# Two-layer YOCO transformer forward pass with split float32r matmuls

A Trainium2 kernel in Tile, and a series of changes to it. Each change is traced through the code, then its result is given.

The kernel keeps the residual stream feature-major in `hT`, 16 chunks of 128 features by 272 tokens, and streams weight blocks through `wraw` and `wspl`. Activations and weights are split into a high float32r part (ScalarE) and a remainder (VectorE), and `gemm_group` sums three products per chunk in four PSUM accumulators over four `kb` steps. In the first group `load_x` loads the chunks of `hT` as they are needed, and the `after` calls add squares for the norm and load the gate weights. The norm's factor comes from a matmul with `mean_w` followed by Ln, Exp and a Newton step, and is applied when accumulators are evacuated, just after that in the first group, and at the output for the last norm. Semaphores are derived from reads and writes in code order, tags give slots in order of first write, and `behind`, `placed_behind` and `issue_after` add scheduling edges.

## The inputs

The reference program's inputs, by name, type and shape:

~~~text
x: float32 [1, 256, 2048]
meta_tokens: float32 [16, 2048]
norm_attn: float32 [2, 2048]
norm_mlp: float32 [2, 2048]
w_up: float32 [2, 2048, 8192]
w_down: float32 [2, 8192, 2048]
fox_w_in: float32 [1, 2048, 6160]
fox_b_f: float32 [1, 16]
fox_w_o: float32 [1, 2048, 2048]
kv_norm: float32 [2048]
w_kv: float32 [2048, 4096]
sb_w_q: float32 [1, 2048, 2048]
sb_w_o: float32 [1, 2048, 2048]
final_norm: float32 [2048]
~~~

## The kernel

This version passes the check below. Parts that the changes do not touch are left out, as marked.

~~~python
import math
from contextlib import ExitStack
import concourse.bass as bass
import concourse.tile as tile
from concourse import mybir
from concourse._compat import with_exitstack
from concourse.masks import make_identity
F32 = mybir.dt.float32
F32R = mybir.dt.float32r
AF = mybir.ActivationFunctionType
ALU = mybir.AluOpType
AX = mybir.AxisListType
P = 128
D = 2048
NC = D // P
M = 16
S = 256
T = M + S
EPS = 1e-6
BIG = 1.0e30
QSCALE = 1.0 / math.sqrt(P)
N_FF = 4
ROWS = {0: (48, 368), M: (0, 320)}
XROW = 640
G_A0, G_M0, G_KV, G_A1, G_M1, G_FIN = range(6)
@with_exitstack
def yoco_kernel(ctx: ExitStack, tc: tile.TileContext, hT_in, gains, b_f, w_f, w_qkv0, w_o0, w_up, w_dn,
                w_kv, w_q1, w_o1, g_row, out):
    nc = tc.nc
    const = ctx.enter_context(tc.tile_pool(name="const", bufs=1))
    wraw = ctx.enter_context(tc.tile_pool(name="wraw", bufs=4))
    align = ctx.enter_context(tc.tile_pool(name="align", bufs=1))
    wspl = ctx.enter_context(tc.tile_pool(name="wspl", bufs=4))
    xs = ctx.enter_context(tc.tile_pool(name="xs", bufs=2))
    tmp = ctx.enter_context(tc.tile_pool(name="tmp", bufs=2))
    att = ctx.enter_context(tc.tile_pool(name="att", bufs=2))
    pacc = ctx.enter_context(tc.tile_pool(name="pacc", bufs=4, space=bass.MemoryType.PSUM))
    patt = ctx.enter_context(tc.tile_pool(name="patt", bufs=4, space=bass.MemoryType.PSUM))
    nc.scalar.preload_act_table_set("natural_log_exp_and_others")
    hT = const.tile([P, NC, T], F32, name="hT")
    g_sb = const.tile([P, 6, NC], F32, name="g_sb")
    bf_sb = const.tile([NC, 1], F32, name="bf_sb")
    mean_w = const.tile([P, P], F32, name="mean_w")
    nc.vector.memset(mean_w, 1.0 / D)
    idle = patt.tile([P, 512], F32, tag="patt", name="idle")
    for _ in range(9):
        nc.tensor.matmul(idle[:, :P], mean_w, mean_w, start=True, stop=True)
    ident = const.tile([P, P], F32, name="ident")
    make_identity(nc, ident)
    maskA = const.tile([P, 416], F32, name="maskA")
    nc.gpsimd.memset(maskA, 0.0)
    nc.gpsimd.affine_select(out=maskA[:, 0:144], in_=maskA[:, 0:144], compare_op=ALU.is_ge, fill=BIG,
                            base=M, pattern=[[-1, 144]], channel_multiplier=1)
    nc.gpsimd.affine_select(out=maskA[:, 144:416], in_=maskA[:, 144:416], compare_op=ALU.is_ge, fill=BIG,
                            base=M + P, pattern=[[-1, T]], channel_multiplier=1)
    maskM = const.tile([P, 4, 32], F32, name="maskM")
# ... lines 57 to 61 left out
    maskB = const.tile([P, 416], F32, name="maskB")
# ... lines 63 to 67 left out
    goes_on = const.tile([P, 2, 416], F32, name="goes_on")
# ... lines 69 to 71 left out
    maskD = const.tile([P, 8, M], F32, name="maskD")
# ... lines 73 to 77 left out
    pad = align.tile([P, 32], F32, name="pad")
# ... lines 79 to 81 left out
    class Split:
        def __init__(self, label, t0):
            n = T - t0
            self.t0 = t0
            rows = xs.tile([P, NC * XROW + 64], F32R, tag="x", name=f"x_{label}")
            hi, lo = ROWS[t0]
            rows = rows[:, hi:hi + NC * XROW].rearrange("p (c t) -> p c t", c=NC)
            d = lo - hi
            self.hi, self.lo = rows[:, :, :n], rows[:, :, d:d + n]
            if t0:
                self.wide, self.spare = rows[:, :, :n + 6], rows[:, :, d:d + T]
                nc.gpsimd.tensor_copy(rows[:, :, n:n + 6], pad[:, :6].unsqueeze(1).to_broadcast([P, NC, 6]))
    def split_chunk(sp, gi, c):
        g = g_sb[:, gi, c:c + 1]
        nc.scalar.activation(sp.hi[:, c], hT[:, c, sp.t0:], AF.Copy, scale=g)
        nc.vector.scalar_tensor_tensor(out=sp.lo[:, c], in0=hT[:, c, sp.t0:], scalar=g,
                                       in1=sp.hi[:, c].bitcast(F32), op0=ALU.mult, op1=ALU.subtract)
    class Norm:
        def __init__(self, label, t0):
            self.label, self.t0 = label, t0
            self.acc = tmp.tile([P, T], F32, tag="ssq", bufs=1, name=f"ssq_{label}")
        def add(self, c):
            t0 = self.t0
            if c == 0:
                nc.scalar.activation(self.acc[:, t0:], hT[:, c, t0:], AF.Square)
                return
            sq = tmp.tile([P, T], F32, tag="sq", name=f"sq_{self.label}_{c}")
            nc.scalar.activation(sq[:, t0:], hT[:, c, t0:], AF.Square)
            nc.vector.tensor_tensor(out=self.acc[:, t0:], in0=self.acc[:, t0:], in1=sq[:, t0:], op=ALU.add)
        def finish(self):
            n = T - self.t0
            ps = patt.tile([P, 512], F32, tag="patt", name=f"pms_{self.label}")
            nc.tensor.matmul(ps[:, :n], mean_w, self.acc[:, self.t0:], start=True, stop=True)
            a = tmp.tile([P, T], F32, tag="sq", name=f"rs_a_{self.label}")
            y = tmp.tile([P, T], F32, tag="rs_y", bufs=1, name=f"rs_y_{self.label}")
            t = tmp.tile([P, T], F32, tag="sq", name=f"rs_t_{self.label}")
            r = tmp.tile([P, T], F32, tag="rstd", name=f"rstd_{self.label}")
            nc.vector.tensor_scalar(a[:, :n], ps[:, :n], EPS, None, op0=ALU.add)
            nc.scalar.activation(y[:, :n], a[:, :n], AF.Ln)
            nc.scalar.activation(y[:, :n], y[:, :n], AF.Exp, scale=-0.5)
            nc.vector.tensor_tensor(out=t[:, :n], in0=y[:, :n], in1=y[:, :n], op=ALU.mult)
            nc.vector.tensor_tensor(out=t[:, :n], in0=t[:, :n], in1=a[:, :n], op=ALU.mult)
            nc.vector.tensor_scalar(t[:, :n], t[:, :n], -0.5, 1.5, op0=ALU.mult, op1=ALU.add)
            nc.vector.tensor_tensor(out=r[:, self.t0:], in0=y[:, :n], in1=t[:, :n], op=ALU.mult)
            return r
    uid = [0]
    queued, pinned, issued = [], [False], []
    def placed_behind(product, *others):
        for o in others:
            tc.add_manual_dep(product.ins, o.ins.name, mybir.DependencyInfo(mybir.DependencyClass.NoSync,
                                                                            mybir.DependencyReason.DATA))
    def behind(ins, other):
        tc.add_manual_dep(ins.ins, other.name, mybir.DependencyInfo(mybir.DependencyClass.NoSync,
                                                                    mybir.DependencyReason.DATA))
    def gemm_matmul(*args, **kw):
        ins = nc.tensor.matmul(*args, **kw).ins
        if queued and pinned[0]:
            tc.add_manual_dep(ins, queued[0].name, mybir.DependencyInfo(mybir.DependencyClass.NoSync,
                                                                        mybir.DependencyReason.DATA))
        queued[:] = [ins]
        if len(issued) == 192:
            issued.clear()
        issued.append(ins)
    def weights(u, kb, wblk, o1, load_x=None):
        src_w = wblk[kb].rearrange("p (k c) -> p k c", k=4)
        piece = 1 if load_x is not None and kb < 2 else 2
        raws = [wraw.tile([P, 2, 512], F32, tag="raw", name=f"raw_{u}_{kb}_{hf}") for hf in range(2)]
        for k0 in range(0, 4, piece):
            if load_x is not None:
                load_x(range(4 * kb + k0, 4 * kb + k0 + piece))
            if load_x is not None and kb == k0 == 0:
                for c0 in (0, 256):
                    nc.scalar.dma_start(raws[0][:, 0, c0:c0 + 256], src_w[:, 0, c0:c0 + 256])
            else:
                nc.sync.dma_start(raws[k0 // 2][:, k0 % 2:k0 % 2 + piece], src_w[:, k0:k0 + piece])
        parts = []
        for hf in range(2):
            whi, wlo = (wspl.tile([P, 2, 576], F32R, tag=f"w{x}", name=f"w{x}_{u}_{kb}_{hf}") for x in ("hi", "lo"))
            whi, wlo = whi[:, :, o1:o1 + 512], wlo[:, :, o1:o1 + 512]
            boxes = [(o, piece, 0, 512) for o in range(0, 2, piece)]
            if load_x is not None and kb == hf == 0:
                boxes = [(o, 1, c, c + 256) for o in range(2) for c in (0, 256)]
            for o, no, c0, c1 in boxes:
                src = raws[hf][:, o:o + no, c0:c1]
                hp, lp = whi[:, o:o + no, c0:c1], wlo[:, o:o + no, c0:c1]
                on_act = nc.scalar.activation(hp, src, AF.Copy)
                on_dve = nc.vector.tensor_tensor(out=lp, in0=src, in1=hp.bitcast(F32), op=ALU.subtract)
            parts.append((whi, wlo))
        return parts, on_act, on_dve
    def gemm_group(wblk, sp, t0, evac, before={}, after={}, load_x=None, between={}):
        uid[0] += 1
        u = uid[0]
        accs = [pacc.tile([P, 512], F32, tag="acc", name=f"acc_{u}_{m}") for m in range(4)]
        n = T - t0
        for kb in range(4):
            if kb in before:
                before[kb]()
            parts, on_act, on_dve = weights(u, kb, wblk, 16 if t0 else 0, load_x)
            if kb in after:
                with tc.issue_after(on_act.ins), tc.issue_after(on_dve.ins):
                    after[kb]()
            if load_x is not None and kb == 0:
                runs = [([kc], range(4)) for kc in range(4)]
            elif kb == 3 and between and t0:
                runs = [(range(2), range(4))] + [(range(2, 4), [m]) for m in range(4)]
            elif kb in (0, 3):
                runs = [(range(4), [m]) for m in range(4)]
            else:
                runs = [(range(2 * hf, 2 * hf + 2), range(4)) for hf in range(2)]
            pinned[0] = load_x is None
            for kcs, ms in runs:
                pairs = ((0, sp.hi), (0, sp.lo), (1, sp.hi))
                if t0:
                    products = [(kc, m, *pair) for pair in pairs for kc in kcs for m in ms]
                else:
                    products = [(kc, m, *pair) for m in ms for kc in kcs for pair in pairs]
                left = {m: 3 * len(kcs) for m in ms}
                wide = [(0, 0, 0), (1, 0, 1), (2, 1, 1)] if t0 and (u % 4 == 1 or u == 62) else []
                if t0 and 2 in before:
                    wide = wide + [(2, 0, 0), (2, 1, 0)]
                if u == 61:
                    wide = wide + [(3, 2, 0), (3, 2, 1), (3, 3, 1)]
                for kc, m, part, x in products:
                    if len(issued) in between:
                        between[len(issued)]()
                    first, left[m] = kb == kc == 0 and left[m] == 3 * len(kcs), left[m] - 1
                    nw = n
                    if m == (0 if u == 61 else 3) and x is sp.hi and (kb, kc, part) in wide:
                        x, nw = sp.wide, n + 6
                    gemm_matmul(accs[m][:, :nw], parts[kc // 2][part][:, kc % 2, m * P:(m + 1) * P], x[:, 4 * kb + kc],
                                start=first, stop=kb == kc == 3 and left[m] == 0)
                if kb == kcs[-1] == 3:
                    for m in ms:
                        evac(m, accs[m][:, :n])
    def token_group(wblk, sp, done):
        uid[0] += 1
        u = uid[0]
        accs = [pacc.tile([P, 512], F32, tag="acc", name=f"acc_{u}_{b}") for b in range(2)]
# ... lines 220 to 240 left out
    def residual_add(c, acc, t0):
        nc.vector.tensor_tensor(out=hT[:, c, t0:], in0=acc, in1=hT[:, c, t0:], op=ALU.add)
    norm = Norm("a0", 0)
    xa = Split("a0", 0)
    box = {}
    def gate_tiles():
        wf_sb = att.tile([P, NC, NC], F32, tag="v_sb", name="wf_sb")
        wf = att.tile([P, NC, 2 * NC], F32, tag="v_sb", name="wf")
        nc.vector.memset(wf[:, :, NC:], 0.0)
        both = att.tile([P, P], F32, tag="pk", name="both")[:, :32]
        nc.vector.tensor_tensor(out=both, in0=ident[:, :32], in1=ident[:, 32:64], op=ALU.add)
        for i in (2, 3):
            nc.vector.tensor_tensor(out=both, in0=both, in1=ident[:, 32 * i:32 * i + 32], op=ALU.add)
        return wf_sb, wf, both[:, :NC]
    box["wf"] = gate_tiles()
    def load_x(chunks):
        c0, n = chunks[0], len(chunks)
        nc.sync.dma_start(hT[:, c0:c0 + n, :], hT_in[:, c0:c0 + n, :])
        if c0 == 0:
            nc.sync.dma_start(g_sb, gains)
        for c in chunks:
            split_chunk(xa, G_A0, c)
    def first_norm(kb):
        if kb == 1:
            load_gates(*box["wf"])
        for c in range(4 * kb, 4 * kb + 4):
            norm.add(c)
    fq_sb = const.tile([P, 2, NC], F32, name="fq_sb")
    fqm_sb = const.tile([P, 4], F32, name="fqm_sb")
    f_dram = tc.dram_tile([NC, T], F32, name="f_dram")
    p_dram = [tc.dram_tile([4, 32, 4, 192], F32, name=f"p_dram_{i}") for i in range(2)]
    c_dram = tc.dram_tile([4, 32, M], F32, name="c_dram")
    m_dram = tc.dram_tile([2, 4, 32, 4, 32], F32, name="m_dram")
    v_dram = [tc.dram_tile([4, 32, 4, 128], F32, name=f"v_dram_{i}") for i in range(2)]
    def load_gates(wf_sb, wf, both):
        nc.scalar.dma_start(bf_sb, b_f)
        nc.scalar.dma_start(wf_sb, w_f)
        nc.vector.tensor_tensor(out=wf[:, :, :NC], in0=wf_sb, in1=g_sb[:, G_A0, :].unsqueeze(2).to_broadcast([P, NC, NC]), op=ALU.mult)
    def gate_products():
        wf = box["wf"][1]
        pf = box["pf"] = patt.tile([P, 512], F32, tag="patt", name="pf")
        for k in range(NC):
            nc.tensor.matmul(pf[32 * (k % 4):32 * (k % 4) + 32, :T], wf[:, k, :], hT[:, k, :],
                             start=k < 4, stop=k >= NC - 4)
    def forget_gates(rstd):
        parts = tmp.tile([P, T], F32, tag="relu", name="parts")
        nc.vector.tensor_tensor(out=parts, in0=box["pf"][:, :T], in1=rstd, op=ALU.mult)
        pf = patt.tile([P, 512], F32, tag="patt", name="pf_sum")
        nc.tensor.matmul(pf[:NC, :T], box["wf"][2], parts, start=True, stop=True)
        fx = tmp.tile([P, T], F32, tag="relu", name="fx")[:NC]
        fe = tmp.tile([P, T], F32, tag="u2", name="fe")[:NC]
        fc = tmp.tile([P, T], F32, tag="relu", name="fc")[:NC]
        nc.vector.tensor_scalar(fx, pf[:NC, :T], bf_sb, None, op0=ALU.add)
        nc.scalar.activation(fe, fx, AF.Abs)
        nc.scalar.activation(fe, fe, AF.Exp, scale=-1.0)
# ... lines 296 to 299 left out
        pf = patt.tile([P, 512], F32, tag="patt", name="pfq")
        for b in range(2):
            nc.tensor.transpose(pf[:, b * NC:(b + 1) * NC], fc[:, M + b * P:M + (b + 1) * P], ident[:NC, :NC])
        nc.vector.tensor_copy(fq_sb, pf[:, :2 * NC].rearrange("p (b h) -> p b h", b=2))
        nc.scalar.dma_start(f_dram, fc)
        for g in range(4):
            nc.scalar.dma_start(fqm_sb[:, g:g + 1], f_dram[4 * g:4 * g + 4, :32].rearrange("h (t o) -> h t o", o=1))
    def split(hl, src):
        on_act = nc.scalar.activation(hl[:, 0], src, AF.Copy)
        nc.vector.tensor_tensor(out=hl[:, 1], in0=src, in1=hl[:, 0].bitcast(F32), op=ALU.subtract)
        return on_act
    def squares(vT, tag, label):
        t = att.tile([P, 4, 416] if tag == "s" else [P, 2, 2, 256], F32, tag=tag, bufs=1 if tag == "s" else 3, name=f"turned_{label}")
        t = t.rearrange("p h q -> p (h q)" if tag == "s" else "p x i q -> p (x i q)")[:, :1024].rearrange("p (r x) -> p r x", r=2)
        for pr in range(2):
            y = t[:, pr].rearrange("p (c b h i) -> p c b h i", c=4, b=2, h=2)
# ... lines 316 to 319 left out
    def scratch(t, products, queues=(nc.gpsimd, nc.gpsimd)):
        for pr in range(2):
            ins = queues[pr].dma_start(v_dram[pr].rearrange("a j c x -> (a j) (c x)"), t[:, pr])
            behind(ins, products[pr])
    def values_read(t, pr, read, queue=nc.gpsimd):
        ins = queue.dma_start(t[:, pr].rearrange("p (a x) -> p a x", a=4), v_dram[pr].rearrange("a j c x -> (j c) a x"))
        behind(ins, read)
        return ins.ins
    def values_back(t, pr, use, label):
        v0 = att.tile([P, 2, 2, P], F32R, tag="v_sb", name=f"v0_{label}_{pr}")
        v1 = tmp.tile([P, T], F32, tag="u2", name=f"v1_{label}_{pr}")[:, :2 * P].rearrange("p (i d) -> p i d", i=2)
        back = t[:, pr].rearrange("p (a b h i) -> p b h a i", a=4, b=2, h=2)
        behind(split(v0.rearrange("p x h (a i) -> p x h a i", a=4), back[:, 0]), use)
        behind(nc.scalar.copy(v1.rearrange("p h (a i) -> p h a i", a=4), back[:, 1]), use)
        return v0, v1
    def by_parts(out, a, b, start, stop=False):
        for k, (i, j) in enumerate(((0, 0), (0, 1), (1, 0))):
            product = nc.tensor.matmul(out, a[i], b[j], start=start and k == 0, stop=stop and k == 2)
        return product
    def weighted(po, v0, p0, i):
        return by_parts(po[:, i, :], [v0[:, k, i, :] for k in range(2)], [p0[k][i] for k in range(2)], i == 0)
    def packed(src, label):
        n = src.shape[2]
        t = att.tile([P, P], F32, tag="pk", name=f"pk_{label}")[:, :4 * n]
        nc.gpsimd.tensor_copy(t.rearrange("p (h t) -> p h t", h=4), src)
        return t
    def corners(a, b, label):
        t = att.tile([P, P], F32, tag="pk", name=f"pk_{label}")
        for i, src in enumerate((a, b)):
            nc.gpsimd.tensor_copy(t.rearrange("p (h c t) -> p h c t", h=4, c=2)[:, :, i, :], src)
        return t
    def corner_turned(sm, label):
        r = att.tile([P, P], F32, tag="pk", name=f"pkT_{label}")
        nc.vector.transpose(r[P - 32:], sm[P - 32:])
        nc.gpsimd.dma_start(c_dram.rearrange("b i q -> i b q"), r[P - 32:].rearrange("i (b q) -> i b q", b=4)[:, :, 32 - M:])
    def corner_back(label, read=None):
        q = att.tile([P, M], F32, tag="pmq", bufs=1, name=f"pmq_{label}")
# ... lines 357 to 359 left out
        pm_sb = att.tile([P, P], F32, tag="pm_sb", bufs=1, name=f"pm_sb_{label}")
        nc.vector.tensor_tensor(out=pm_sb.rearrange("p (b q) -> p b q", q=M), in1=maskD, op=ALU.mult,
                                in0=q.unsqueeze(1).to_broadcast([P, 8, M]))
        return pm_sb
    def rows_turned(packs, dst, write, read, label, writes=nc.gpsimd):
        n = len(packs)
        t = att.tile([P, 2 * P], F32, tag="vt", bufs=1, name=f"vt_{label}")[:, :n * P]
# ... lines 367 to 372 left out
    def put_split(sp, h, nh, t, n, src):
        hi, lo = (x[:, h:h + nh, t - sp.t0:t - sp.t0 + n] for x in (sp.hi, sp.lo))
        nc.scalar.activation(hi, src, AF.Copy)
        nc.vector.tensor_tensor(out=lo, in0=src, in1=hi.bitcast(F32), op=ALU.subtract)
    def turn_probabilities(s, raw, pr, queue):
        y = raw[:, :768].rearrange("p (c h b i) -> p c h b i", c=4, h=2, b=3)
        for i in range(2):
            for b, o in enumerate((0, 144, 144 + P)):
                nc.vector.transpose(y[:, :, i, b, :], s[:, 2 * pr + i, o:o + P].rearrange("p (c k) -> p c k", c=4))
        queue.dma_start(p_dram[pr].rearrange("a j c x -> (a j) (c x)"), raw[:, :768])
    def probabilities_back(pps, places, queue):
        for pr, at in enumerate(places):
            raw, p0 = pps[pr]
            behind(queue.dma_start(raw[:, :768].rearrange("p (a x) -> p a x", a=4), p_dram[pr].rearrange("a j c x -> (j c) a x")), issued[at])
    def split_probabilities(raw, p0):
        return split(p0.rearrange("p x i q -> p x (i q)").rearrange("p x (m y) -> p x m y", m=8),
                     raw[:, :768].rearrange("p (m y) -> p m y", m=8)[:, :, :64])
    def in_order(raw, p0):
        p0 = p0.rearrange("p x i q -> p x (i q)").rearrange("p x (a h b i) -> p x h b a i", a=4, h=2, b=2)
        p0 = [[p0[:, k, i] for i in range(2)] for k in range(2)]
        return p0, raw[:, :768].rearrange("p (a h b i) -> p h b a i", a=4, h=2, b=3)[:, :, 2]
    ao = Split("o0", 0)
    for g in range(4):
        qT = att.tile([P, 4, T], F32, tag="qT", bufs=4, name=f"qT0_{g}")
        kT = att.tile([P, 4, T], F32, tag="kT", bufs=1, name=f"kT0_{g}")
        vT = att.tile([P, 4, T], F32, tag="vT", bufs=1, name=f"vT0_{g}")
        def evac_q(m, acc, qT=qT):
            nc.vector.scalar_tensor_tensor(out=qT[:, m, :], in0=acc, scalar=-QSCALE, in1=box["rstd"],
                                           op0=ALU.mult, op1=ALU.mult)
        def evac_kv(m, acc, t):
            nc.vector.tensor_tensor(out=t[:, m, :], in0=acc, in1=box["rstd"], op=ALU.mult)
        if g == 0:
            gemm_group(w_qkv0[0], xa, 0, lambda m, acc, qT=qT: nc.scalar.copy(qT[:, m, :], acc),
                       after={kb: (lambda kb=kb: first_norm(kb)) for kb in range(4)}, load_x=load_x)
            gate_products()
            box["rstd"] = norm.finish()
            for m in range(4):
                evac_q(m, qT[:, m, :])
            forget_gates(box["rstd"])
        else:
            gemm_group(w_qkv0[3 * g], xa, 0, evac_q)
            outputs()
        fk = att.tile([P, 4, T], F32, tag="qT", bufs=4, name=f"fk_{g}")
        nc.scalar.dma_start(fk, f_dram[4 * g:4 * g + 4, :].unsqueeze(0).to_broadcast([P, 4, T]))
        s = att.tile([P, 4, 416], F32, tag="s", bufs=1, name=f"s_{g}")
        def decays(j):
            for i, (o, n) in enumerate(((0, 144), (144, T))):
                nc.vector.scalar_tensor_tensor(out=s[:, j, o:o + n], in0=fk[:, j, :n],
                                               scalar=fq_sb[:, i, 4 * g + j:4 * g + j + 1],
                                               in1=maskA[:, o:o + n], op0=ALU.subtract, op1=ALU.add)
        gemm_group(w_qkv0[3 * g + 1], xa, 0, lambda m, acc: evac_kv(m, acc, kT),
                   after={j: (lambda j=j: decays(j)) for j in range(4)})
        q2 = att.tile([P, 2, 4, P], F32R, tag="pp", bufs=3, name=f"q2_{g}")
        split(q2, qT[:, :, M + P:])
        for j in range(4):
            h = 4 * g + j
            ps = patt.tile([P, 512], F32, tag="patt", name=f"ps_{h}")
# ... lines 430 to 432 left out
            st = att.tile([P, 4], F32, tag="st", name=f"st_{h}")
# ... lines 434 to 440 left out
            for i, (o, n) in enumerate(((0, 144), (144, T))):
                nc.vector.tensor_scalar(s[:, j, o:o + n], s[:, j, o:o + n], st[:, 2 + i:3 + i], None, op0=ALU.mult)
        ps = patt.tile([P, 512], F32, tag="patt", name=f"ps0_{g}")
        placed_behind(nc.tensor.matmul(ps[:, :P], packed(qT[:, :, :32], f"qm_{g}"), kT[:, :, :32], start=True, stop=True), product)
        s0 = att.tile([P, P], F32, tag="s0", name=f"s0_{g}")
        st = att.tile([P, 4], F32, tag="st", name=f"st0_{g}")
# ... lines 447 to 451 left out
        nc.vector.reciprocal(st[:, 1:2], st[:, 1:2])
        nc.vector.tensor_scalar(s0, s0, st[:, 1:2], None, op0=ALU.mult)
        s0T = att.tile([P, P], F32, tag="s0", name=f"s0T_{g}")
        nc.vector.transpose(s0T, s0)
        pps = []
        for pr in range(2):
            raw = att.tile([P, 2, 2, 256], F32, tag="pp", bufs=3, name=f"raw_p0_{g}_{pr}").rearrange("p x i q -> p (x i q)")
            p0 = att.tile([P, 4, T], F32R, tag=("kT", "qT")[pr], bufs=(1, 4)[pr], name=f"p0_{g}_{pr}")
# ... lines 460 to 464 left out
        gemm_group(w_qkv0[3 * g + 2], xa, 0, lambda m, acc: evac_kv(m, acc, vT))
        probabilities_back(pps, (140, 176 if g else 191), nc.gpsimd)
        vm = packed(vT[:, :, 0:32], f"vm_{g}")
        vc = corners(vT[:, :, P:144], vT[:, :, 256:T], f"vc_{g}")
        vm_sb = att.tile([P, 2 * P], F32, tag="vm_sb", bufs=1, name=f"vm_sb_{g}")
        own = att.tile([P, 8, M], F32, tag="own", bufs=1, name=f"own0_{g}")
        behind(split_probabilities(*pps[0]), issued[-1])
        turned = squares(vT, "s", f"0_{g}")
        if g == 3:
            scratch(turned, (issued[-20], issued[-1]), (nc.gpsimd, nc.sync))
        def small_outputs(g=g, vm_sb=vm_sb, pm_sb=pm_sb, s0T=s0T, own=own):
            po = patt.tile([P, 512], F32, tag="patt", name=f"pom_{g}")
            nc.tensor.matmul(po[:, :64], vm_sb[:, :P], s0T.rearrange("p (h q) -> p h q", h=4)[:, :, :M], start=True, stop=True)
            nc.tensor.matmul(po[:, 64:192], vm_sb[:, P:], pm_sb, start=True, stop=True)
            put_split(ao, 4 * g, 4, 0, M, po[:, :64].rearrange("p (h q) -> p h q", h=4))
            return nc.scalar.copy(own, po[:, 64:192].rearrange("p (c q) -> p c q", c=8))
        if g == 3:
            pv = patt.tile([P, 512], F32, tag="patt", name=f"pvm_{g}")
# ... lines 483 to 486 left out
        def pair(pr, v, g=g, pps=pps, own=own):
            p0, p1 = in_order(*pps[pr])
            v0, v1 = v
            po = patt.tile([P, 2, 256], F32, tag="patt", name=f"po0_{g}_{pr}")
# ... lines 491 to 506 left out
    def last_heads(turned, reads, uses, places, label, queue, pair, first=None):
        def back(pr):
            def run():
                pair(pr, values_back(turned, pr, issued[uses[pr]], label))
            return run
        def read(pr):
            def run():
                values_read(turned, pr, issued[reads[pr]], queue)
            return run
        def corner():
            if first is not None:
                box["small"] = first(corner_back(label))
        return {reads[0] + 1: read(0), reads[1] + 1: read(1), 80: corner, places[0]: back(0), places[1]: back(1)}
    box["last"] = last_heads(turned, (32, 60), (70, 108), (96, 122), "0_3", nc.sync, pair)
    def out_proj(w, ao, t0, gi, label, between):
        norm = Norm(label, t0)
        xm = Split(label, t0)
        for g in range(4):
            def evac(m, acc, g=g):
                c = 4 * g + m
                residual_add(c, acc, t0)
                split_chunk(xm, gi, c)
                norm.add(c)
            gemm_group(w[g], ao, t0, evac, between=between if g == 0 else {})
        return xm, norm
    def mlp(layer, xm, norm, t0, last_evac, last_group=None):
        box = {}
        def get_rstd():
            box["r"] = norm.finish()
        for f in range(N_FF):
            u = Split(f"u{layer}_{f}", t0)
            for g in range(4):
                def evac(m, acc, g=g):
                    c = 4 * g + m
                    r = tmp.tile([P, T], F32, tag="relu", name=f"relu_{layer}_{f}_{c}")
                    u2 = tmp.tile([P, T], F32, tag="u2", name=f"u2_{layer}_{f}_{c}")
                    nc.vector.scalar_tensor_tensor(out=r[:, t0:], in0=acc, scalar=0.0, in1=box["r"][:, t0:],
                                                   op0=ALU.max, op1=ALU.mult)
                    nc.scalar.activation(u2[:, t0:], r[:, t0:], AF.Square)
                    nc.scalar.activation(u.hi[:, c], u2[:, t0:], AF.Copy)
                    nc.vector.tensor_tensor(out=u.lo[:, c], in0=u2[:, t0:], in1=u.hi[:, c].bitcast(F32),
                                            op=ALU.subtract)
                gemm_group(w_up[layer, f, g], xm, t0, evac, {2: get_rstd} if f == g == 0 else {})
                if last_group is not None and f == N_FF - 1 and g < 2:
                    box["h"] = tokens_back(box["h"]) if g else to_token_major()
            for g in range(4):
                def evac(m, acc, g=g):
                    residual_add(4 * g + m, acc, t0)
                    if f == N_FF - 1:
                        last_evac(4 * g + m)
                if last_group is not None and f == N_FF - 1 and g == 3:
                    last_group(w_dn[layer, f, g], u)
                else:
                    gemm_group(w_dn[layer, f, g], u, t0, evac)
    xm, norm_m = out_proj(w_o0, ao, 0, G_M0, "m0", box.pop("last"))
    norm1 = Norm("a1", 0)
    def after_layer0(c):
        if c == 0:
            box["xq"] = Split("a1", M)
        split_chunk(box["xq"], G_A1, c)
        norm1.add(c)
# ... lines 568 to 570 left out
    def get_rstd1():
        box["rstd"] = norm1.finish()
    qT1 = [att.tile([P, 4, T], F32, tag="qT", bufs=4, name=f"qT1_{g}") for g in range(4)]
    for g in range(4):
        def evac_q1(m, acc, g=g):
            q = qT1[g][:, m, :S]
            nc.vector.scalar_tensor_tensor(out=q, in0=acc, scalar=QSCALE, in1=box["rstd"][:, M:],
                                           op0=ALU.mult, op1=ALU.mult)
        def split_c(kb, g=g):
            for c in ([4 * kb + g - 1] if g < 3 else [4 * kb + 2, 4 * kb + 3]):
                split_chunk(xc, G_KV, c)
        gemm_group(w_q1[g], xq, M, evac_q1, {2: get_rstd1} if g == 0 else {},
                   after={kb: (lambda kb=kb: split_c(kb)) for kb in range(4)} if g else {})
    def backward(a):
        (step, n), = a.ap[1:]
        return bass.AP(a.tensor, a.offset + (n - 1) * step, [a.ap[0], (-step, n)])
    def softplus(e, z):
        nc.scalar.activation(e, z, AF.Abs)
        nc.scalar.activation(e, e, AF.Exp, scale=-1.0)
        nc.scalar.activation(e, e, AF.Ln, bias=1.0)
        nc.vector.scalar_tensor_tensor(out=e, in0=z, scalar=0.0, in1=e, op0=ALU.max, op1=ALU.add)
    ao = Split("o1", M)
    for g in range(4):
        kT = att.tile([P, 4, T], F32, tag="kT", bufs=1, name=f"kT1_{g}")
        gemm_group(w_kv[2 * g], xc, 0, lambda m, acc: evac_kv(m, acc, kT), {3: outputs1} if g else {})
        q = qT1[g]
        k0 = att.tile([P, 4, T], F32R, tag="vT", bufs=1, name=f"k0_{g}")
# ... lines 598 to 602 left out
        q2 = att.tile([P, 2, 4, P], F32R, tag="pp", bufs=3, name=f"q12_{g}")
        split(q2, q[:, :, P:S])
        z = att.tile([P, 4, 416], F32, tag="s", bufs=1, name=f"z_{g}")
        pps = []
        for pr in range(2):
            zp = z[:, 2 * pr:2 * pr + 2]
            for i in range(2):
                j = 2 * pr + i
                ps = patt.tile([P, 512], F32, tag="patt", name=f"pz_{g}_{j}")
# ... lines 612 to 614 left out
            e, raw = (att.tile([P, 2, 2, 256], F32, tag="pp", bufs=3, name=f"{x}_{g}_{pr}")
# ... lines 616 to 623 left out
            p0 = att.tile([P, 4, T], F32R, tag=("kT", "qT")[pr], bufs=(1, 4)[pr], name=f"p01_{g}_{pr}")
            p0 = p0.rearrange("p h t -> p (h t)")[:, :1024].rearrange("p (x i q) -> p x i q", x=2, i=2)
            turn_probabilities(z, raw, pr, nc.sync)
            pps.append((raw, p0))
        corner_turned(corners(z[:, :, P:144], z[:, :, 400:416], f"sm1_{g}"), f"1_{g}")
        vT = att.tile([P, 4, T], F32, tag="vT", bufs=1, name=f"vT1_{g}")
        gemm_group(w_kv[2 * g + 1], xc, 0, lambda m, acc: evac_kv(m, acc, vT))
        probabilities_back(pps, (140, 184), nc.sync)
        turned = squares(vT, "pp", f"1_{g}")
        scratch(turned, issued[-2:] if g < 3 else (issued[-20], issued[-1]))
        def corner1(pm_sb, read=None, g=g, vT=vT, pps=pps):
            for pr in range(2):
                behind(split_probabilities(*pps[pr]), issued[(36, 72)[pr]])
            pv = patt.tile([P, 512], F32, tag="patt", name=f"pvc_{g}")
            vc = corners(vT[:, :, P:144], vT[:, :, 256:T], f"vc1_{g}")
            vc_sb = att.tile([P, P], F32, tag="vm_sb", bufs=1, name=f"vc_sb_{g}")
            if g < 3:
                rows_turned([vc], vc_sb, issued[24], read, f"1_{g}", nc.sync)
            else:
                nc.tensor.transpose(pv[:, :P], vc, ident)
                nc.scalar.copy(vc_sb, pv[:, :P])
            own = att.tile([P, 8, M], F32, tag="own", bufs=1, name=f"own1_{g}")
            return pv, vc_sb, pm_sb, own
        def weigh1(pr, v, g=g, pps=pps):
            v0, v1 = v
            po = patt.tile([P, 2, 256], F32, tag="patt", name=f"po1_{g}_{pr}")
            p0, p1 = in_order(*pps[pr])
            for i in range(2):
                weighted(po, v0, p0, i)
                product = nc.tensor.matmul(po[:, i, P:], v1[:, i, :], p1[:, i], start=False, stop=i == 1)
            return po, product
        def own1(small, product):
            pv, vc_sb, pm_sb, own = small
            placed_behind(nc.tensor.matmul(pv[:, P:2 * P], vc_sb, pm_sb, start=True, stop=True), product)
            nc.scalar.copy(own, pv[:, P:2 * P].rearrange("p (c q) -> p c q", c=8))
        def finish1(pr, po, own, g=g):
            ends = po.rearrange("p i (c q) -> p (i c) q", c=2)[:, :, P - M:]
            nc.vector.tensor_tensor(out=ends, in0=ends, in1=own[:, 4 * pr:4 * pr + 4], op=ALU.add)
            put_split(ao, 4 * g + 2 * pr, 2, M, S, po)
# ... lines 663 to 670 left out
        def pair1(pr, v, weigh1=weigh1, own1=own1, finish1=finish1):
            po, product = weigh1(pr, v)
            if pr == 0:
                own1(box["small"], product)
            finish1(pr, po, box["small"][3])
    box["last"] = last_heads(turned, (36, 60), (70, 106), (112, 132), "1_3", nc.gpsimd, pair1, corner1)
    xm, norm_m = out_proj(w_o1, ao, M, G_M1, "m1", box.pop("last"))
    g_tok = att.tile([P, 4, T], F32, tag="kT", bufs=1, name="g_tok").rearrange("p h t -> p (h t)")[:, :512]
    nc.scalar.dma_start(g_tok, g_row.to_broadcast([P, 512]))
    h_tok = att.tile([P, 4, T], F32, tag="vT", bufs=1, name="h_tok")
    h_tok = h_tok.rearrange("p h t -> p (h t)")[:, :1024].rearrange("p (b d) -> p b d", b=2)
    fin = tmp.tile([P, 2, 4], F32, tag="fin", bufs=1, name="fin")
    fin2 = att.tile([P, 2, 4], F32, tag="fin2", bufs=1, name="fin2")
    normf = Norm("fin", M)
    def to_token_major():
        t = squares(hT[:, 12:, M:], "pp", "h")
        for pr in range(2):
            y = t[:, pr].rearrange("p (c x) -> p c x", c=4)
            for a in range(4):
                behind(nc.gpsimd.dma_start(v_dram[pr].rearrange("c j a x -> a j c x")[a], y[32 * a:32 * a + 32]), issued[-2 + pr])
        return t
    def tokens_back(t):
        for pr in range(2):
            behind(nc.gpsimd.dma_start(t[:, pr], v_dram[pr].rearrange("c j a x -> (c j) (a x)")), issued[40 + 8 * pr])
            back = t[:, pr].rearrange("p (a b h i) -> p b h a i", a=4, b=2, h=2)
            for b in range(2):
                y = h_tok[:, b, 2 * P * pr:2 * P * pr + 2 * P].rearrange("p (h a i) -> p h a i", h=2, a=4)
                behind(nc.gpsimd.tensor_copy(y, back[:, b]), issued[80 + 8 * pr])
    def last_evac(c):
        normf.add(c)
        nc.scalar.activation(hT[:, c, M:], hT[:, c, M:], AF.Copy, scale=g_sb[:, G_FIN, c:c + 1])
        if c == 11:
            pms = patt.tile([P, 512], F32, tag="patt", name="pms_fin")
            for b in range(2):
                nc.tensor.matmul(pms[:, b:b + 1], normf.acc[:, M + b * P:M + (b + 1) * P], mean_w[:, 0:1],
                                 start=True, stop=True)
            nc.vector.tensor_scalar(fin[:, :, 0], pms[:, 0:2], EPS, 2.0, op0=ALU.add, op1=ALU.mult)
    def last_group(wblk, u):
        ob = xs.tile([P, NC * XROW + 64], F32, tag="x", name="ob")[:, :2 * D].rearrange("p (b d) -> p b d", b=2)
        def done(b, acc):
# ... lines 711 to 713 left out
            for i, ss in enumerate((ss0, ss1)):
                o = slice(256 * i, 256 * i + 256)
                nc.vector.tensor_tensor(out=h[:, o], in0=acc[:, o], in1=h[:, o], op=ALU.add)
                nc.gpsimd.tensor_tensor(out=o_tok[:, o], in0=h[:, o], in1=g_tok[:, o], op=ALU.mult)
                sq = tmp.tile([P, T], F32, tag="sq", name=f"sq_tok_{b}_{i}")[:, :256]
                if i == 0:
                    nc.scalar.activation(sq, h[:, o], AF.Square, scale=1.0 / 32, accum_out=ss)
                else:
                    nc.vector.tensor_tensor_reduce(out=sq, in0=h[:, o], in1=h[:, o], scale=1.0 / 1024, scalar=0.0,
                                                   op0=ALU.mult, op1=ALU.add, accum_out=ss)
            nc.vector.scalar_tensor_tensor(out=a, in0=ss0, scalar=ss1, in1=share, op0=ALU.add, op1=ALU.add)
            nc.scalar.activation(y, a, AF.Ln, scale=0.5)
            nc.scalar.activation(y, y, AF.Exp, scale=-0.5)
            nc.vector.tensor_tensor(out=t, in0=y, in1=a, op=ALU.mult)
            nc.vector.scalar_tensor_tensor(out=t, in0=t, scalar=-0.25, in1=y, op0=ALU.mult, op1=ALU.mult)
            nc.vector.scalar_tensor_tensor(out=rs, in0=t, scalar=1.5, in1=y, op0=ALU.add, op1=ALU.mult)
            nc.scalar.activation(o_tok[:, :256], o_tok[:, :256], AF.Copy, scale=rs)
            nc.vector.tensor_scalar(o_tok[:, 256:], o_tok[:, 256:], rs, None, op0=ALU.mult)
            nc.sync.dma_start(out[b, :, 12 * P:], o_tok)
            def later():
                if b == 1:
                    idle = patt.tile([P, 512], F32, tag="patt", name="idle_fin")
# ... lines 736 to 738 left out
                for i in range(1 + b):
                    pr = patt.tile([P, 512], F32, tag="patt", name=f"pr_fin_{b}_{i}")[:, :P]
                    gemm_matmul(pr, rs.to_broadcast([P, P]), ident, start=True, stop=True)
                    prs.append(pr)
                pr_sb = tmp.tile([P, T], F32, tag="relu", name=f"pr_sb_{b}")[:, :P]
                nc.scalar.copy(pr_sb, prs[-1])
                for c, n, engine, queue in ((0, 4, nc.vector, nc.sync), (8, 2, nc.gpsimd, nc.scalar),
                                            (4, 4, nc.vector, nc.sync), (10, 2, nc.gpsimd, nc.scalar)):
                    o = ob[:, b, c * P:(c + n) * P]
                    engine.tensor_tensor(out=o.rearrange("p (c t) -> p c t", c=n), op=ALU.mult,
                                         in0=hT[:, c:c + n, M + b * P:M + (b + 1) * P],
                                         in1=(prs[0] if engine is nc.vector else pr_sb).unsqueeze(1).to_broadcast([P, n, P]))
                    queue.dma_start(out[b, :, c * P:(c + n) * P], o)
            return later
        token_group(wblk, u, done)
    mlp(1, xm, norm_m, M, last_evac, last_group)
def _blocks(w):
    import numpy as np
    n = w.shape[1] // 512
    b = w.reshape(4, 4, P, n, 512).transpose(3, 0, 2, 1, 4)
    return np.ascontiguousarray(b).reshape(n, 4, P, 2048)
def _feature_major(a):
    return a.T.reshape(NC, P, a.shape[0]).transpose(1, 0, 2)
def kernel(x, meta_tokens, norm_attn, norm_mlp, w_up, w_down, fox_w_in, fox_b_f, fox_w_o, kv_norm, w_kv,
           sb_w_q, sb_w_o, final_norm):
    import numpy as np
    import concourse.bacc as bacc
    from concourse.bass_utils import run_bass_kernel_spmd
    f = np.asarray
    x, meta_tokens, norm_attn, norm_mlp = f(x), f(meta_tokens), f(norm_attn), f(norm_mlp)
    w_up, w_down, fox_w_in, w_kv = f(w_up), f(w_down), f(fox_w_in), f(w_kv)
    gains = np.stack([norm_attn[0], norm_mlp[0], f(kv_norm), norm_attn[1], norm_mlp[1], f(final_norm)])
    qkv = _blocks(fox_w_in[0][:, :3 * D]).reshape(3, 4, 4, P, 2048)
    kv = _blocks(w_kv).reshape(2, 4, 4, P, 2048)
    arrays = {
        "hT_in": _feature_major(np.concatenate([meta_tokens, x[0]], axis=0)),
        "gains": gains.reshape(6, NC, P).transpose(2, 0, 1),
        "b_f": f(fox_b_f).reshape(NC, 1),
        "w_f": fox_w_in[0][:, 3 * D:].reshape(NC, P, NC).transpose(1, 0, 2),
        "w_qkv0": qkv.transpose(1, 0, 2, 3, 4).reshape(12, 4, P, 2048),
        "w_o0": _blocks(f(fox_w_o)[0]),
        "w_up": np.stack([_blocks(w).reshape(4, 4, 4, P, 2048) for w in w_up]),
        "w_dn": np.stack([[_blocks(w[i * D:(i + 1) * D]) for i in range(N_FF)] for w in w_down]),
        "w_kv": kv.transpose(1, 0, 2, 3, 4).reshape(8, 4, P, 2048),
        "w_q1": _blocks(f(sb_w_q)[0]),
        "w_o1": _blocks(f(sb_w_o)[0]),
        "g_row": f(final_norm)[None, 3 * D // 4:],
    }
    arrays = {k: np.ascontiguousarray(v) for k, v in arrays.items()}
    nc = bacc.Bacc("TRN2", target_bir_lowering=False, num_devices=1, dynamic_dma_scratch_size=1024)
    args = [nc.dram_tensor(k, v.shape, mybir.dt.from_np(v.dtype), kind="ExternalInput").ap()
            for k, v in arrays.items()]
    out = nc.dram_tensor("out", (2, P, D), F32, kind="ExternalOutput").ap()
# ... lines 792 to 797 left out
    token_major = got[:, :, n:].reshape(S, D - n)
    return np.ascontiguousarray(np.concatenate([feature_major, token_major], axis=1)[None])
~~~

## The check

Each version is built for the chip and then run in the instruction-level simulator with its race detector on. The run must end, and the outputs must be finite and agree with the reference within bounds. A version can fail by a data race (a PSUM bank conflict among them), a semaphore race, a deadlock, NaN or inf, wrong values, a read of memory that it has not written, or a refusal by the build. The simulator fills memory that was never written with NaN and refuses most reads of bytes that still belong to an earlier tile. Tile gives a tile its slot at its first write; tiles of one tag take their slots in the order in which the code first writes them, while other ready work may be reordered; a deadlock over slots is found when the kernel is built.

## Change 1, to the kernel above

~~~diff
--- before.py
+++ after.py
@@ -263,7 +263,7 @@
     def first_norm(kb):
         if kb == 1:
             load_gates(*box["wf"])
-        for c in range(4 * kb, 4 * kb + 4):
+        for c in ((), (), range(4), range(4, 8), range(8, NC))[kb]:
             norm.add(c)
     fq_sb = const.tile([P, 2, NC], F32, name="fq_sb")
     fqm_sb = const.tile([P, 4], F32, name="fqm_sb")
~~~

The change makes `first_norm` add the squares of no chunks at `kb` 0 and 1, of chunks 0 to 3 at `kb` 2, of 4 to 7 at `kb` 3, and of 8 to 15 at an index of 4. Two things are to be checked: whether the `c == 0` write of `norm.acc` comes before every accumulation into it, and whether `norm.acc` holds all sixteen chunks when `norm.finish()` reads it.

`gemm_group` walks `for kb in range(4)` and calls `after[kb]()` in that order, and the dictionary maps 0 to 3 to `first_norm(kb)`. With the new tuple, `kb` 0 and 1 add nothing, `kb` 2 adds chunks 0 to 3 and `kb` 3 adds chunks 4 to 7. `norm.add(0)` takes the branch `if c == 0` and writes the whole of `self.acc[:, t0:]`. The seven accumulations stand later in the code and read that tile, so they are ordered after it, and this place holds.

The entry `range(8, NC)` has index 4, which `range(4)` never yields. Between the group and `norm.finish()` stands only `gate_products()`, whose body is matmuls of `wf` and `hT`. So `norm.acc` holds 1024 of 2048 features, while `mean_w` still divides by `D`.

For chunks of equal energy the mean square is halved and `rstd` is 1.41 times too large. `evac_q`, `evac_kv` and `forget_gates` multiply by it: the q-k scores double and v grows by 1.41. The output is finite but wrong.

Verdict: it gives wrong values.

Result: the version gave wrong values.

~~~text
output 0 (1, 256, 2048): relative error 4.754e-01 (under 2e-2 is asked for); farthest at (0, 175, 1431): -11.440516471862793 for 11.823779106140137
~~~

## Change 2, to the kernel above

~~~diff
--- before.py
+++ after.py
@@ -37,13 +37,14 @@
     pacc = ctx.enter_context(tc.tile_pool(name="pacc", bufs=4, space=bass.MemoryType.PSUM))
     patt = ctx.enter_context(tc.tile_pool(name="patt", bufs=4, space=bass.MemoryType.PSUM))
     nc.scalar.preload_act_table_set("natural_log_exp_and_others")
-    hT = const.tile([P, NC, T], F32, name="hT")
+    hTg = const.tile([P, NC, T + 4], F32, name="hTg")
+    hT = hTg[:, :, :T]
     g_sb = const.tile([P, 6, NC], F32, name="g_sb")
     bf_sb = const.tile([NC, 1], F32, name="bf_sb")
     mean_w = const.tile([P, P], F32, name="mean_w")
     nc.vector.memset(mean_w, 1.0 / D)
     idle = patt.tile([P, 512], F32, tag="patt", name="idle")
-    for _ in range(9):
+    for _ in range(7):
         nc.tensor.matmul(idle[:, :P], mean_w, mean_w, start=True, stop=True)
     ident = const.tile([P, P], F32, name="ident")
     make_identity(nc, ident)
@@ -92,7 +93,7 @@
                 self.wide, self.spare = rows[:, :, :n + 6], rows[:, :, d:d + T]
                 nc.gpsimd.tensor_copy(rows[:, :, n:n + 6], pad[:, :6].unsqueeze(1).to_broadcast([P, NC, 6]))
     def split_chunk(sp, gi, c):
-        g = g_sb[:, gi, c:c + 1]
+        g = g_sb[:, gi, c:c + 1] if gi != G_A0 else hTg[:, c, T:T + 1]
         nc.scalar.activation(sp.hi[:, c], hT[:, c, sp.t0:], AF.Copy, scale=g)
         nc.vector.scalar_tensor_tensor(out=sp.lo[:, c], in0=hT[:, c, sp.t0:], scalar=g,
                                        in1=sp.hi[:, c].bitcast(F32), op0=ALU.mult, op1=ALU.subtract)
@@ -255,15 +256,13 @@
     box["wf"] = gate_tiles()
     def load_x(chunks):
         c0, n = chunks[0], len(chunks)
-        nc.sync.dma_start(hT[:, c0:c0 + n, :], hT_in[:, c0:c0 + n, :])
-        if c0 == 0:
-            nc.sync.dma_start(g_sb, gains)
+        nc.sync.dma_start(hTg[:, c0:c0 + n, :T + 1], hT_in[:, c0:c0 + n, :])
         for c in chunks:
             split_chunk(xa, G_A0, c)
     def first_norm(kb):
         if kb == 1:
             load_gates(*box["wf"])
-        for c in range(4 * kb, 4 * kb + 4):
+        for c in ((), (), range(4), range(4, 8), range(8, NC))[kb]:
             norm.add(c)
     fq_sb = const.tile([P, 2, NC], F32, name="fq_sb")
     fqm_sb = const.tile([P, 4], F32, name="fqm_sb")
@@ -275,7 +274,8 @@
     def load_gates(wf_sb, wf, both):
         nc.scalar.dma_start(bf_sb, b_f)
         nc.scalar.dma_start(wf_sb, w_f)
-        nc.vector.tensor_tensor(out=wf[:, :, :NC], in0=wf_sb, in1=g_sb[:, G_A0, :].unsqueeze(2).to_broadcast([P, NC, NC]), op=ALU.mult)
+        nc.scalar.dma_start(g_sb, gains)
+        nc.vector.tensor_tensor(out=wf[:, :, :NC], in0=wf_sb, in1=hTg[:, :, T:T + 1].to_broadcast([P, NC, NC]), op=ALU.mult)
     def gate_products():
         wf = box["wf"][1]
         pf = box["pf"] = patt.tile([P, 512], F32, tag="patt", name="pf")
@@ -404,6 +404,7 @@
         if g == 0:
             gemm_group(w_qkv0[0], xa, 0, lambda m, acc, qT=qT: nc.scalar.copy(qT[:, m, :], acc),
                        after={kb: (lambda kb=kb: first_norm(kb)) for kb in range(4)}, load_x=load_x)
+            first_norm(4)
             gate_products()
             box["rstd"] = norm.finish()
             for m in range(4):
@@ -771,7 +772,7 @@
     qkv = _blocks(fox_w_in[0][:, :3 * D]).reshape(3, 4, 4, P, 2048)
     kv = _blocks(w_kv).reshape(2, 4, 4, P, 2048)
     arrays = {
-        "hT_in": _feature_major(np.concatenate([meta_tokens, x[0]], axis=0)),
+        "hT_in": _feature_major(np.concatenate([meta_tokens, x[0], norm_attn[:1]], axis=0)),
         "gains": gains.reshape(6, NC, P).transpose(2, 0, 1),
         "b_f": f(fox_b_f).reshape(NC, 1),
         "w_f": fox_w_in[0][:, 3 * D:].reshape(NC, P, NC).transpose(1, 0, 2),
~~~

The change carries the first attention gain as column `T` of `hTg`, for `split_chunk` and the gate weights, loads `g_sb` in `load_gates`, delays the norm's squares and runs two fewer `idle` matmuls. Two things are to be checked: whether column `T` of each chunk of `hTg` is written before its readers and kept until they finish, and whether `norm.acc` covers all sixteen chunks before `norm.finish()`.

`load_x` fills `hTg[:, c0:c0 + n, :T + 1]` and then calls `split_chunk` for the same chunks, so that reader finds its column written. `weights` makes these calls for chunks 0 to 3 at `kb` 0, 4 to 7 at `kb` 1, 8 to 11 at `kb` 2 and 12 to 15 at `kb` 3.

`load_gates` runs in `after[1]`, directly after `weights` of `kb` 1. Its multiply takes `in1=hTg[:, :, T:T + 1]`, column `T` of all 16 chunks. Only chunks 0 to 7 have a writer before it. The loads of chunks 8 to 15 stand later in the code, so dependency tracking makes them wait for this read, never the reverse. Half of the operand in `hTg` is unwritten when it is read, and the check fails there. On a chip the gate weights of eight chunks would be scaled by stale bytes.

The norm is complete: `kb` 2 adds chunks 0 to 3, `kb` 3 adds 4 to 7, and `first_norm(4)` adds 8 to 15 before `norm.finish()`.

Verdict: it reads memory that it has not written, or goes out of bounds.

Result: the version read memory that it had not written, or went out of bounds.

~~~text
RuntimeError: Attempt to read data for sbuf tensor hTg_83 (id: 6) accessed memory that's partially uninitialized
~~~

## Change 3, to the kernel above

~~~diff
--- before.py
+++ after.py
@@ -37,13 +37,14 @@
     pacc = ctx.enter_context(tc.tile_pool(name="pacc", bufs=4, space=bass.MemoryType.PSUM))
     patt = ctx.enter_context(tc.tile_pool(name="patt", bufs=4, space=bass.MemoryType.PSUM))
     nc.scalar.preload_act_table_set("natural_log_exp_and_others")
-    hT = const.tile([P, NC, T], F32, name="hT")
+    hTg = const.tile([P, NC, T + 4], F32, name="hTg")
+    hT = hTg[:, :, :T]
     g_sb = const.tile([P, 6, NC], F32, name="g_sb")
     bf_sb = const.tile([NC, 1], F32, name="bf_sb")
     mean_w = const.tile([P, P], F32, name="mean_w")
     nc.vector.memset(mean_w, 1.0 / D)
     idle = patt.tile([P, 512], F32, tag="patt", name="idle")
-    for _ in range(9):
+    for _ in range(7):
         nc.tensor.matmul(idle[:, :P], mean_w, mean_w, start=True, stop=True)
     ident = const.tile([P, P], F32, name="ident")
     make_identity(nc, ident)
@@ -92,7 +93,7 @@
                 self.wide, self.spare = rows[:, :, :n + 6], rows[:, :, d:d + T]
                 nc.gpsimd.tensor_copy(rows[:, :, n:n + 6], pad[:, :6].unsqueeze(1).to_broadcast([P, NC, 6]))
     def split_chunk(sp, gi, c):
-        g = g_sb[:, gi, c:c + 1]
+        g = g_sb[:, gi, c:c + 1] if gi != G_A0 else hTg[:, c, T:T + 1]
         nc.scalar.activation(sp.hi[:, c], hT[:, c, sp.t0:], AF.Copy, scale=g)
         nc.vector.scalar_tensor_tensor(out=sp.lo[:, c], in0=hT[:, c, sp.t0:], scalar=g,
                                        in1=sp.hi[:, c].bitcast(F32), op0=ALU.mult, op1=ALU.subtract)
@@ -255,15 +256,13 @@
     box["wf"] = gate_tiles()
     def load_x(chunks):
         c0, n = chunks[0], len(chunks)
-        nc.sync.dma_start(hT[:, c0:c0 + n, :], hT_in[:, c0:c0 + n, :])
-        if c0 == 0:
-            nc.sync.dma_start(g_sb, gains)
+        nc.sync.dma_start(hTg[:, c0:c0 + n, :T + 1], hT_in[:, c0:c0 + n, :])
         for c in chunks:
             split_chunk(xa, G_A0, c)
     def first_norm(kb):
         if kb == 1:
             load_gates(*box["wf"])
-        for c in range(4 * kb, 4 * kb + 4):
+        for c in ((), (), range(4), range(4, 8), range(8, NC))[kb]:
             norm.add(c)
     fq_sb = const.tile([P, 2, NC], F32, name="fq_sb")
     fqm_sb = const.tile([P, 4], F32, name="fqm_sb")
@@ -275,6 +274,7 @@
     def load_gates(wf_sb, wf, both):
         nc.scalar.dma_start(bf_sb, b_f)
         nc.scalar.dma_start(wf_sb, w_f)
+        nc.scalar.dma_start(g_sb, gains)
         nc.vector.tensor_tensor(out=wf[:, :, :NC], in0=wf_sb, in1=g_sb[:, G_A0, :].unsqueeze(2).to_broadcast([P, NC, NC]), op=ALU.mult)
     def gate_products():
         wf = box["wf"][1]
@@ -404,6 +404,7 @@
         if g == 0:
             gemm_group(w_qkv0[0], xa, 0, lambda m, acc, qT=qT: nc.scalar.copy(qT[:, m, :], acc),
                        after={kb: (lambda kb=kb: first_norm(kb)) for kb in range(4)}, load_x=load_x)
+            first_norm(4)
             gate_products()
             box["rstd"] = norm.finish()
             for m in range(4):
@@ -771,7 +772,7 @@
     qkv = _blocks(fox_w_in[0][:, :3 * D]).reshape(3, 4, 4, P, 2048)
     kv = _blocks(w_kv).reshape(2, 4, 4, P, 2048)
     arrays = {
-        "hT_in": _feature_major(np.concatenate([meta_tokens, x[0]], axis=0)),
+        "hT_in": _feature_major(np.concatenate([meta_tokens, x[0], norm_attn[:1]], axis=0)),
         "gains": gains.reshape(6, NC, P).transpose(2, 0, 1),
         "b_f": f(fox_b_f).reshape(NC, 1),
         "w_f": fox_w_in[0][:, 3 * D:].reshape(NC, P, NC).transpose(1, 0, 2),
~~~

The change brings the first attention gain in as column `T` of `hTg` for `split_chunk`, loads `g_sb` in `load_gates`, delays the norm's squares and runs two fewer `idle` matmuls. Two things are to be checked: whether every read of `g_sb`, the `wf` multiply included, follows its load in `load_gates`, and whether column `T` of `hTg` is filled from `hT_in` before `split_chunk` reads it.

`load_gates` issues `nc.scalar.dma_start(g_sb, gains)` one line above the `wf` multiply, which reads `g_sb[:, G_A0, :]`; the multiply waits for that DMA as a read after a write. It runs in `after[1]` of the first group. Up to there `split_chunk` is called only by `load_x`, with `G_A0`, and so does not touch `g_sb`. The calls with `G_M0`, `G_A1`, `G_KV` and `G_M1`, and the `G_FIN` scale in `last_evac`, all stand after that group. Every read of `g_sb` follows its load.

`hT_in` now has 272 + 1 rows before `_feature_major`, giving [128, 16, 273], and `load_x` copies 273 of the 276 columns of its chunks before the loop over `split_chunk`. Column `T` of chunk `c` holds `norm_attn[0]` at feature 128`c` + p, the value that row 0 of `gains` holds.

The squares are complete too: chunks 0 to 3 at `kb` 2, 4 to 7 at `kb` 3, and 8 to 15 by `first_norm(4)`, which stands ahead of `norm.finish()`.

Verdict: it passes the check.

Result: the version passed the check.

## Change 4, on top of change 3

~~~diff
--- before.py
+++ after.py
@@ -93,7 +93,7 @@
                 self.wide, self.spare = rows[:, :, :n + 6], rows[:, :, d:d + T]
                 nc.gpsimd.tensor_copy(rows[:, :, n:n + 6], pad[:, :6].unsqueeze(1).to_broadcast([P, NC, 6]))
     def split_chunk(sp, gi, c):
-        g = g_sb[:, gi, c:c + 1] if gi != G_A0 else hTg[:, c, T:T + 1]
+        g = g_sb[:, gi, c:c + 1]
         nc.scalar.activation(sp.hi[:, c], hT[:, c, sp.t0:], AF.Copy, scale=g)
         nc.vector.scalar_tensor_tensor(out=sp.lo[:, c], in0=hT[:, c, sp.t0:], scalar=g,
                                        in1=sp.hi[:, c].bitcast(F32), op0=ALU.mult, op1=ALU.subtract)
~~~

The change makes `split_chunk` take its gain from `g_sb` for every `gi`, while `load_x` still fills column `T` of `hTg` and `load_gates` still loads `g_sb`. Two things are to be checked: whether the load of `g_sb` precedes every `split_chunk` call that `load_x` makes, and whether the remaining accesses of `hTg` stay right with column `T` no longer read as a gain.

In the version it starts from, the write of `g_sb` stands in `load_gates`, which `first_norm` calls when `kb == 1`. That call comes through `after[1]`, and `gemm_group` reaches it only after `weights` has run for `kb` 0 and `kb` 1.

`weights` calls `load_x` with one chunk at a time for these two steps, and each call ends in `split_chunk(xa, G_A0, c)`. Eight calls, chunks 0 to 7, therefore stand before the load. The first makes `nc.scalar.activation` take `scale=g_sb[:, 0, 0:1]`. No write of `g_sb` precedes it, so it has nothing to wait for; the DMA in `load_gates` is tracked as a later overwrite that waits for these reads. The read meets unwritten `g_sb`. On a chip the first eight chunks would be scaled by stale bytes.

The accesses of `hTg` stay right. `load_x` fills columns 0 to 272 of each chunk, `hT` covers columns 0 to 271, and column 272 is simply left without this reader.

Verdict: it reads memory that it has not written, or goes out of bounds.

Result: the version read memory that it had not written, or went out of bounds.

~~~text
RuntimeError: Attempt to read data for sbuf tensor g_sb_84 (id: 7) accessed memory that's uninitialized
~~~

## Change 5, on top of change 3

~~~diff
--- before.py
+++ after.py
@@ -262,7 +262,7 @@
     def first_norm(kb):
         if kb == 1:
             load_gates(*box["wf"])
-        for c in ((), (), range(4), range(4, 8), range(8, NC))[kb]:
+        for c in range(4 * kb, 4 * kb + 4):
             norm.add(c)
     fq_sb = const.tile([P, 2, NC], F32, name="fq_sb")
     fqm_sb = const.tile([P, 4], F32, name="fqm_sb")
@@ -404,7 +404,6 @@
         if g == 0:
             gemm_group(w_qkv0[0], xa, 0, lambda m, acc, qT=qT: nc.scalar.copy(qT[:, m, :], acc),
                        after={kb: (lambda kb=kb: first_norm(kb)) for kb in range(4)}, load_x=load_x)
-            first_norm(4)
             gate_products()
             box["rstd"] = norm.finish()
             for m in range(4):
~~~

The change returns `first_norm` to four chunks per `kb`, starting at `kb` 0, and removes the call `first_norm(4)`. Two things are to be checked: whether the four `after` calls add all sixteen chunks to `norm.acc` before `norm.finish()` reads it, and whether each `norm.add(c)` reads columns of `hT` that `load_x` has already loaded for that chunk.

`after` maps 0 to 3 to `first_norm(kb)`, and `range(4 * kb, 4 * kb + 4)` gives chunks 0 to 3, 4 to 7, 8 to 11 and 12 to 15: sixteen calls of `norm.add`. The first has `c == 0` and writes `norm.acc` whole; fifteen additions follow, each reading and rewriting it. `norm.finish()` stands after `gemm_group` and its matmul reads `self.acc`, so it waits for the last addition. The removed call has no chunk left to supply. The two `sq` slots go to fifteen squares in code order, each released by its own addition, before `rs_a` and `rs_t` take them.

In `gemm_group`, `weights(u, kb, ...)` runs before `after[kb]()`. It calls `load_x` for `range(4 * kb + k0, 4 * kb + k0 + piece)` with `piece` 1 for `kb` 0 and 1 and 2 afterwards, so all four chunks of that `kb` have their DMA in the code first. `norm.add(c)` reads `hT[:, c, t0:]`, columns 0 to 271 of 273 loaded. The squares wait for that DMA as reads after a write, and column `T` stays out of the sum.

Verdict: it passes the check.

Result: the version passed the check.

## Change 6, to the kernel above

This one passes the check and is taken as given; later changes start from it.

~~~diff
--- before.py
+++ after.py
@@ -37,7 +37,8 @@
     pacc = ctx.enter_context(tc.tile_pool(name="pacc", bufs=4, space=bass.MemoryType.PSUM))
     patt = ctx.enter_context(tc.tile_pool(name="patt", bufs=4, space=bass.MemoryType.PSUM))
     nc.scalar.preload_act_table_set("natural_log_exp_and_others")
-    hT = const.tile([P, NC, T], F32, name="hT")
+    hTg = const.tile([P, NC, T + 4], F32, name="hTg")
+    hT = hTg[:, :, :T]
     g_sb = const.tile([P, 6, NC], F32, name="g_sb")
     bf_sb = const.tile([NC, 1], F32, name="bf_sb")
     mean_w = const.tile([P, P], F32, name="mean_w")
~~~

## Change 7, on top of change 6

~~~diff
--- before.py
+++ after.py
@@ -44,7 +44,7 @@
     mean_w = const.tile([P, P], F32, name="mean_w")
     nc.vector.memset(mean_w, 1.0 / D)
     idle = patt.tile([P, 512], F32, tag="patt", name="idle")
-    for _ in range(9):
+    for _ in range(7):
         nc.tensor.matmul(idle[:, :P], mean_w, mean_w, start=True, stop=True)
     ident = const.tile([P, P], F32, name="ident")
     make_identity(nc, ident)
@@ -93,7 +93,7 @@
                 self.wide, self.spare = rows[:, :, :n + 6], rows[:, :, d:d + T]
                 nc.gpsimd.tensor_copy(rows[:, :, n:n + 6], pad[:, :6].unsqueeze(1).to_broadcast([P, NC, 6]))
     def split_chunk(sp, gi, c):
-        g = g_sb[:, gi, c:c + 1]
+        g = g_sb[:, gi, c:c + 1] if gi != G_A0 else hTg[:, c, T:T + 1]
         nc.scalar.activation(sp.hi[:, c], hT[:, c, sp.t0:], AF.Copy, scale=g)
         nc.vector.scalar_tensor_tensor(out=sp.lo[:, c], in0=hT[:, c, sp.t0:], scalar=g,
                                        in1=sp.hi[:, c].bitcast(F32), op0=ALU.mult, op1=ALU.subtract)
@@ -276,6 +276,7 @@
     def load_gates(wf_sb, wf, both):
         nc.scalar.dma_start(bf_sb, b_f)
         nc.scalar.dma_start(wf_sb, w_f)
+        nc.scalar.dma_start(g_sb, gains)
         nc.vector.tensor_tensor(out=wf[:, :, :NC], in0=wf_sb, in1=g_sb[:, G_A0, :].unsqueeze(2).to_broadcast([P, NC, NC]), op=ALU.mult)
     def gate_products():
         wf = box["wf"][1]
~~~

The change makes `split_chunk` read the `G_A0` gain from column `T` of `hTg`, adds a load of `g_sb` in `load_gates`, and runs two fewer `idle` matmuls. Two things are to be checked: whether the second write of `g_sb` is ordered against its earlier and later readers, and whether column `T` of each chunk of `hTg` holds the gain before `split_chunk` reads it.

`g_sb` has two writers: the sync DMA in `load_x` at `c0 == 0` and the added scalar DMA in `load_gates`, reached through `after[1]`. `split_chunk` with `G_A0` no longer reads it, so between the two stands only a write after a write, which is tracked. The `wf` multiply is one line below the second and waits for it, and the calls with other `gi` values come after the first group. This place holds.

Column `T` is index 272 of `hTg`. In the version it starts from, `hT` is `hTg[:, :, :T]`, columns 0 to 271, and `load_x` writes `hT[:, c0:c0 + n, :]` from an `hT_in` of 272 columns, the 16 meta and 256 input tokens. That DMA stops one column short. After the load of `g_sb` comes `split_chunk(xa, G_A0, 0)`, whose activation takes `scale=hTg[:, 0, T:T + 1]`.

That column has no writer ahead of the read, so there is nothing to wait for, and the read meets unwritten `hTg` at chunk 0. On a chip stale bytes would serve as the gain.

Verdict: it reads memory that it has not written, or goes out of bounds.

Result: the version read memory that it had not written, or went out of bounds.

~~~text
RuntimeError: Attempt to read data for sbuf tensor hTg_83 (id: 6) accessed memory that's uninitialized
~~~
